# A change to a kernel

A Trainium2 kernel in raw Bass. Each change is traced through the code before it is run; then its result is given, and at the end why.

## The inputs

From the reference program:

~~~python
D_MODEL = 1024
BATCH = 1
SEQ = 512
DEPTH = 1
CHUNK = 64
Q_BLOCK = 128
EPS = 1e-6
H_A = 4
DH_A = 64
W_A = H_A * 2 * DH_A
H_B = 8
DH_B = 64
W_B = H_B * DH_B
H_I = 4
D_I = 64
TOPK_MAX = 256
N_MEM = 256
H_X = 4
DH_X = D_MODEL // H_X
N_GROUPS = 4
EXP_PER_GROUP = 8
N_EXPERTS = N_GROUPS * EXP_PER_GROUP
TOP_K_INNER = 2
D_EXPERT = 512
MOE_BLOCK = 256
IN_WIDTHS = (H_A * 2 * DH_A, H_A * 2 * DH_A, H_A * 2 * DH_A, H_B * DH_B, DH_B, DH_B, H_I * D_I, D_I, H_I)
D_IN = sum(IN_WIDTHS)
IN_SPLITS = tuple(sum(IN_WIDTHS[:i + 1]) for i in range(len(IN_WIDTHS) - 1))
kernel_name = "hybrid_diff_dsa_hiermoe_block"
_drawn_inputs = setup_inputs
def setup_inputs(seed: int = 0) -> dict:
    key = jax.random.key(seed)
    ks = jax.random.split(key, 32)
    def nrm(k, shape, scale):
        return jax.random.normal(k, shape, jnp.float32) * scale
    def gain(k, shape):
        return 1.0 + 0.02 * jax.random.normal(k, shape, jnp.float32)
    L, D = DEPTH, D_MODEL
    return {
        "x": nrm(ks[0], (BATCH, SEQ, D), 1.0),
        "mem": nrm(ks[1], (BATCH, N_MEM, D), 1.0),
        "mix_norm": gain(ks[2], (L, D)),
        "w_in": nrm(ks[3], (L, D, D_IN), D ** -0.5),
        "lam_q1": nrm(ks[4], (L, DH_A), 0.1),
        "lam_k1": nrm(ks[5], (L, DH_A), 0.1),
        "lam_q2": nrm(ks[6], (L, DH_A), 0.1),
        "lam_k2": nrm(ks[7], (L, DH_A), 0.1),
        "diff_subln": gain(ks[8], (L, 2 * DH_A)),
        "w_branch_a": nrm(ks[9], (L, W_A, D), W_A ** -0.5),
        "w_branch_b": nrm(ks[10], (L, W_B, D), W_B ** -0.5),
        "w_gate": nrm(ks[11], (L, D, 2 * D), D ** -0.5),
        "b_gate": nrm(ks[12], (L, 2 * D), 0.02),
        "w_out": nrm(ks[13], (L, D, D), D ** -0.5),
        "cross_norm": gain(ks[14], (L, D)),
        "mem_norm": gain(ks[15], (L, D)),
        "w_cq": nrm(ks[16], (L, D, D), D ** -0.5),
        "w_ckv": nrm(ks[17], (L, D, 2 * D), D ** -0.5),
        "w_co": nrm(ks[18], (L, D, D), D ** -0.5),
        "ffn_norm": gain(ks[19], (L, D)),
        "w_group": nrm(ks[20], (L, D, N_GROUPS), D ** -0.5),
        "b_group": nrm(ks[21], (L, N_GROUPS), 0.01),
        "w_router": nrm(ks[22], (L, D, N_EXPERTS), D ** -0.5),
        "b_router": nrm(ks[23], (L, N_EXPERTS), 0.01),
        "w1": nrm(ks[24], (L, N_EXPERTS, D, D_EXPERT), D ** -0.5),
        "w3": nrm(ks[25], (L, N_EXPERTS, D, D_EXPERT), D ** -0.5),
        "w2": nrm(ks[26], (L, N_EXPERTS, D_EXPERT, D), D_EXPERT ** -0.5),
        "final_norm": gain(ks[27], (D,)),
    }
def setup_inputs(seed=0):
    import zlib
    import numpy as np
    out = dict(_drawn_inputs(seed))
    spreads = {}
    factors = {'lam_q2': 2.759,
     'b_gate': 4.429,
     'cross_norm': 6.169,
     'mem_norm': 8.0,
     'b_group': 56.736,
     'b_router': 33.808,
     'final_norm': 9.706,
     'ffn_norm': 8.0}
    for name, (base, spread) in spreads.items():
        noise = np.random.default_rng([zlib.crc32(name.encode()), seed]).standard_normal(out[name].shape)
        drawn = base * np.exp(spread * noise) if base else spread * noise
        out[name] = __import__('jax').numpy.asarray(drawn.astype(out[name].dtype))
    for name, factor in factors.items():
        out[name] = (out[name] * factor).astype(out[name].dtype)
    return out
~~~

## The kernel

This version passes the check below. Parts that the changes do not touch are left out, as marked.

~~~python
import collections
import math
import concourse.bass as bass
from concourse import mybir
EPS = 1e-6
D = 1024
SEQ = 512
P = 128
KT = D // P
TT = SEQ // P
CHUNK = 64
H_A, DH_A = 4, 64
H_B, DH_B = 8, 64
# ... lines 14 to 16 left out
MT = N_MEM // P
H_X = 4
DH_X = D // H_X
# ... lines 20 to 36 left out
def build(nc, x, mem, mix_norm, w_in, lam_q1, lam_k1, lam_q2, lam_k2, diff_subln, w_branch_a, w_branch_b,
# ... lines 38 to 65 left out
    eraw = [at(f"eraw{s}", [P, 2 * WCH], f32, a) for s, a in enumerate(E_SLOTS)]
# ... lines 67 to 72 left out
    xf = at("xf", [P, TT, D], f32, R_A, 16 * KB)
    gates = at("gates", [P, 2 * KT, SEQ], f32, R_B)
    junk_raw = at("junk_raw", [P, D], f32, R_RAW, 44 * KB)
    junk_c = at("junk_c", [P, D], f32, R_C, 36 * KB)
    hn = at("hn", [P, TT, D], f32, R_B)
    qc_hi, qc_lo = (at(f"qc_{n}", [P, 2, 2, SEQ], f32r, R_B, 8 * KB * i) for i, n in enumerate(("hi", "lo")))
# ... lines 79 to 92 left out
    mrow = at("mrow", [P, MT, D], f32, R_C)
# ... lines 94 to 97 left out
    vc_hi = at("vc_hi", [P, MT, D], f32r, R_C, 32 * KB)
    vc_lo = at("vc_lo", [P, MT, D], f32r, R_RAW, 24 * KB)
    oT_hi = at("oT_hi", [P, KT, SEQ], f32r, R_C, 16 * KB)
    fT = at("fT", [P, KT, SEQ], f32, R_C, 16 * KB)
    gain_o = at("gain_o", [P, D], f32, R_C, 4 * KB)
# ... lines 103 to 112 left out
    xrow = at("xrow", [P, TT, D], f32, R_H)
    ya = at("ya", [P, TT, 512], f32, R_H)
    h = at("h", [P, TT, D], f32, R_H)
    blk = at("blk", [P, D], f32, R_C, 16 * KB)
# ... lines 117 to 121 left out
    Yh = at("Yh", [P, D], f32r, R_C)
    Yl = at("Yl", [P, D], f32r, R_C, 32 * KB)
    S = at("S", [P, SEQ], f32r, R_C, 39 * KB)
    h_hi = at("h_hi", [P, TT, D], f32r, E_SLOTS[7])
    h_lo = at("h_lo", [P, TT, D], f32r, E_SLOTS[8])
    o_rows = at("o_rows", [P, TT, D], f32, E_SLOTS[6])
# ... lines 128 to 133 left out
    spare = [at(f"spare{k}", [P, 512], f32, R_C, (28, 32, 0, 2)[k] * KB) for k in range(4)]
    slot_row = at("slot_row", [P, TOPK, SEQ], f32, R_C, 12 * KB)
    junk_t = at("junk_t", [P, D], f32, R_C, 8 * KB)
# ... lines 137 to 141 left out
    Yo = at("Yo", [BLK, D], f32, R_C, 28 * KB)
# ... lines 143 to 149 left out
    slot_i, low_i = (at(n, [P, TOPK * TT], i32, R_C, 23 * KB + 32 * i) for i, n in enumerate(("slot_i", "low_i")))
    low_f, pair_f = (at(n, [P, TOPK * TT], f32, R_C, 23 * KB + 64 + 32 * i) for i, n in enumerate(("low_f", "pair_f")))
# ... lines 152 to 185 left out
    ss = small("ss", [P, 16])
    rs = small("rs", [P, 16])
    nw = small("nw", [P, 16])
    vv = small("vv", [P, 16])
    sqr = small("sqr", [P, 16])
# ... lines 191 to 237 left out
    xrows = nc.dram_tensor("xrows", (SEQ, D), f32).ap()
    ps = [nc.alloc_psum_tensor(f"ps{b}", [P, 512], f32) for b in range(8)]
# ... lines 240 to 252 left out
        for half in (0, 1):
# ... lines 254 to 272 left out
    CH_CV = [tm_chunks(wckv, D + 512 * n) for n in (0, 1)]
# ... lines 274 to 280 left out
    for n, (_, parts) in enumerate(chunks):
# ... lines 282 to 404 left out
    steps += [("norm", "h2"), ("rank",), ("x_at",)]
    use, fills = {}, [0]
    def fill(*key):
        use[key] = (fills[0] % 8, fills[0] // 8)
# ... lines 409 to 438 left out
    bank_uses = [max([n + 1 for b, n in use.values() if b == bank] or [0]) for bank in range(8)]
    sem = nc.alloc_semaphore
# ... lines 441 to 444 left out
    spare_loaded, rows_used, gather_begun = sem("spare_loaded"), sem("rows_used"), sem("gather_begun")
# ... lines 446 to 451 left out
    n_sum, n_mean, n_root, n_out = (sem(n) for n in ("norm_sum", "norm_mean", "norm_root", "norm_out"))
# ... lines 453 to 465 left out
    comb_made, comb_added = sem("comb_made"), sem("comb_added")
    over_loaded, over_pe, over_act, over_dve = (sem(f"over_{n}") for n in ("loaded", "pe", "act", "dve"))
    xf_pooled = sem('xf_pooled')
    xf_stored, x_tab, x_found = sem("xf_stored"), sem("x_tab"), sem("x_found")
    diag_made, rows_made, gate_tab, gates_found = sem("diag_made"), sem("rows_made"), sem("gate_tab"), sem("gates_found")
    rows_spread = sem("rows_spread")
    cleared = sem("cleared")
    over_seen, over_clear, over_tab, over_chain = sem("over_seen"), sem("over_clear"), sem("over_tab"), sem("over_chain")
    over_found, over_x, over_link = sem("over_found"), sem("over_x"), sem("over_link")
    over_read = sem("over_read")
    last_loaded = [sem(f"last_loaded{i}") for i in (0, 1)]
    odd_spread, pairs_known, x_halves, x_firsts = (sem(n) for n in ("odd_spread", "pairs_known", "x_halves", "x_firsts"))
    u_half, gain_halved, out_done = (sem(n) for n in ("u_half", "gain_halved", "out_done"))
    out_scaled = [sem(f"out_scaled{t}") for t in range(TT)]
# ... lines 480 to 486 stand in the diff
        NORM_NO[name] = roots[0] + 1
        roots[0] += {"x": TT // 2, "h2": TT, "out": TT // 2}.get(name, 1)
        NORMS[name] = tiles
        OUT_UPTO[name] = sum(NORMS.values())
        SUM_UPTO[name] = sum(n for a, n in NORMS.items() if a != "ya")
    T_NO = {}
    for s in steps:
        if s[0] in ("xT", "yT", "mT", "cT") or s[0] == "av" and UNITS[s[1]][0] == "B":
            T_NO[s] = len(T_NO) + 1
    def kv(qt):
        return P * (qt + 1)
    halves = [s[1] for s in steps if s[0] == "tm" and s[3] == 0]
    def used_when(n):
        if n in halves:
# ... lines 501 to 515 left out
    SEQ_W = []
# ... lines 517 to 521 left out
    W_AT = {ec: n for n, ec in enumerate(SEQ_W)}
# ... lines 523 to 526 left out
    SPARED = SEQ_W[8]
    REFILL_ROWS = [slice(0, 1), slice(1, 2), slice(2, 4)]
    LOADS, PLACE, LAST_OF = [], {}, {}
    dmas, took = collections.Counter(), [0]
    def take(units, pieces=(None,)):
        slot, half = took[0] // 2 % NS, took[0] % 2
# ... lines 533 to 537 left out
        for i, ec in enumerate(units):
            PLACE[ec] = slot, half + i, half, 16 * dmas[slot, half]
            LAST_OF[slot, half + i] = W_AT[ec] + 1
    for e, c in SEQ_W:
        if e % 2 or c % 2:
            continue
        if (e // 2, c // 2) in HALVED:
            for unit in ((e, c), (e + 1, c), (e, c + 1), (e + 1, c + 1)):
                if unit in SEQ_W[-2:]:
                    take([unit], [slice(0, 1), slice(1, 2)])
                elif unit != SPARED:
# ... lines 549 to 554 left out
    REFILL = next(n for n, load in enumerate(LOADS) if load[-1])
# ... lines 556 to 565 left out
    LANE_BANK = [7, 3]
    LANE_AT = 8
# ... lines 568 to 573 left out
    def expert_src(e, c, n):
        v = (w1v, w3v, w2v)[c // 2]
        if c >= 4 and isinstance(e, int) and e // 2 == NPAIR - 1:
            v = w2v_last
        rows = 4 if c < 4 else 2
        k = slice(rows * (c % 2), rows * (c % 2 + n))
        if isinstance(e, int):
            return v[e, :, k]
        return v[bass.ds(e, 1), :, k].rearrange("e p k n -> (e p) k n")
    def row_tile(kk):
        return slice(kk, D, 8)
    def hidden_tile(ff, p=0):
        return slice(P * ff, P * ff + P) if p == NPAIR - 1 else slice(ff, DE, 4)
    def unit_rows(e, c, k):
        if (e, c) == SPARED:
            return spare[k][:, :]
        slot, half, _, _ = PLACE[e, c]
        return eraw[slot][:, WCH * half + 512 * k:WCH * half + 512 * k + 512]
    def place_view(slot, start, c, n):
        return eraw[slot][:, start:start + WCH * n].rearrange("p (k n) -> p k n", n=512 if c < 4 else D)
    block = nc.Block()
    with block:
        @block.sync
        def _(sp):
# ... lines 598 to 603 left out
            for i, v in enumerate((lam_q1, lam_k1, lam_q2, lam_k2)):
# ... lines 605 to 612 left out
            def load_units(n):
                slot, half, e, c, halves, rows, _ = LOADS[n]
                dst, src = place_view(slot, WCH * half, c, halves), expert_src(e, c, halves)
# ... lines 616 to 625 left out
            for s in steps:
                if s == ("norm", "h2"):
# ... lines 628 to 630 left out
                    sp.dma_start(gain_o[:, :], final_norm.partition_broadcast(P)).then_inc(gain_loaded, 16)
# ... lines 632 to 642 left out
                        load_chunk(s[1] + RING - 1)
                elif s == ("cscore", H_X - 1):
                    b, n = use["fm", CH_CQ[-1], 1]
                    sp.wait_ge(bank_full[b], n + 1)
                    load_place(0)
            for n, places in ((3, (0, 1)), (4, (2,))):
                sp.wait_ge(w_lo, [c for c in range(NCH) if c % RING in places][-1] + 1)
                load_place(n)
            sp.wait_ge(*used_when(CH_CO[1]))
            load_place(5)
            b, n = use["tm", CH_CO[1], TT - 1]
            sp.wait_ge(bank_full[b], n + 1)
            load_place(6)
            sp.wait_ge(route_exp, 1)
# ... lines 657 to 666 stand in the diff
                if n < REFILL + 4:
                    sp.wait_ge(rows_used, 2 * LOADS[n][-2].stop)
                else:
                    sp.wait_ge(e_wused, LOADS[n][-1])
                load_units(n)
            sp.wait_ge(slots_done, 1)
            n_over = sp.value_load(over_i[0:1, 0:1], min_val=0, max_val=MAX_OVER)
            for t in range(TT):
                sp.wait_ge(out_scaled[t], 1)
                sp.dma_start(out[0, P * t:P * t + P, :], o_rows[:, t, :]).then_inc(out_done, 16)
            with sp.If(n_over > 0):
                with sp.Fori(NE, n_over + NE) as i:
                    e = sp.value_load(over_i[0:1, bass.ds(i - (NE - 1), 1)], min_val=0, max_val=NE - 1)
                    sp.wait_ge(e_wused, len(SEQ_W))
                    sp.wait_ge(over_pe, i * 5 - (NE * 5 - 1))
                    for c in range(6):
                        sp.dma_start(place_view(c // 2, WCH * (c % 2), c, 1), expert_src(e, c, 1)).then_inc(over_loaded, 16)
                sp.wait_ge(out_done, 16 * TT)
                sp.wait_ge(lane_stored, 16)
                for t in range(TT):
                    sp.wait_ge(out_again, t + 1)
# ... lines 688 to 690 left out
            sp.wait_ge(lane_stored, 16)
        @block.gpsimd
        def _(pool):
            links = [0]
            def link(ins):
                links[0] += 1
                ins.then_inc(pool_chain, 1)
                pool.wait_ge(pool_chain, links[0])
# ... lines 699 to 727 left out
            def take_pair(p):
                pool.memset(blk[:, :], 0.0).then_inc(cleared, 1)
# ... lines 730 to 732 left out
                    pool.wait_ge(xf_pooled, 16)
                    pool.wait_ge(x_found, 1)
                pool.indirect_dma_start(out=blk[:, :], out_offset=None, in_=xrows,
                                        in_offset=bass.IndirectOffsetOnAxis(ap=x_at[:, p:p + 1], axis=0),
                                        bounds_check=SEQ - 1, oob_is_err=False).then_inc(blk_loaded, 16)
                if p == 0:
                    pool.memset(mark[:, :], 0.0).then_inc(gather_begun, 1)
            pool.wait_ge(onehots, 1)
            take_pair(0)
            pool.wait_ge(xt_done, 1)
            take_pair(1)
            for p in range(2, NPAIR):
                pool.wait_ge(xt_done, p)
                take_pair(p)
# ... lines 747 to 753 stand in the diff
            with pool.If(n_over > 0):
                pool.wait_ge(lane_stored, 16)
                with pool.Fori(NE, n_over + NE) as i:
                    pool.wait_ge(over_found, i - (NE - 1))
                    pool.sem_inc(over_seen, 1)
                    pool.memset(blk[0:BLK, :], 0.0).then_inc(over_clear, 1)
                    pool.wait_ge(over_clear, i - (NE - 1))
                    pool.sem_inc(over_seen, 1)
                    pool.indirect_dma_start(out=blk[0:BLK, :], out_offset=None, in_=xrows,
                                            in_offset=bass.IndirectOffsetOnAxis(ap=cur_i[:, 0:1], axis=0),
                                            bounds_check=SEQ - 1, oob_is_err=False).then_inc(over_x, 16)
        @block.scalar
        def _(act):
            def tile_of(*key):
# ... lines 768 to 775 left out
            def root(name, c, step=0):
                act.wait_ge(n_mean, NORM_NO[name] + step)
                act.activation(sqr[:, c], vv[:, c], ACT.Sqrt).then_inc(n_root, 1)
            def norm(name):
# ... lines 780 to 782 left out
                if name == "x":
                    act.wait_ge(const_done, 1)
                    act.activation(sqr[:, 15:16], ident[:, 0:1], ACT.Sqrt)
                first = SUM_UPTO[name] - NORMS[name]
                for t in range(NORMS[name]):
                    if first + t:
                        act.wait_ge(n_sum, first + t)
                    if name == "x":
                        act.wait_ge(x_loaded[t], 16)
                    act.activation(junk_raw[:, :], src[:, t, :], ACT.Square, accum_out=ss[:, t:t + 1]).then_inc(n_sum, 1)
# ... lines 793 to 801 left out
            for s in steps:
                kind = s[0]
                if kind == "cols":
# ... lines 805 to 807 left out
                    act.activation(cols[:, 40:41], p[:, 40:41], ACT.Copy, scale=1.0 - LAMBDA_INIT).then_inc(freed(*s), 1)
# ... lines 809 to 811 left out
                elif kind == "norm":
                    if s[1] != "h2":
                        norm(s[1])
                elif kind == "co":
                    t = s[1]
                    if t == 0:
                        act.activation(sqr[:, 15:16], ident[:, 0:1], ACT.Sqrt)
                        act.wait_ge(const_done, 2)
                        act.activation(odd_b[:, :, :], odd_e[:, :].unsqueeze(1).to_broadcast([P, TT, NE]), ACT.Copy,
                                       scale=0.5 / P).then_inc(odd_spread, 1)
                    act.wait_ge(n_sum, SUM_UPTO["h1"] + t)
                    copied("tm", CH_CO[1], t)
                    act.activation(junk_c[:, :], h[:, t, :], ACT.Square, accum_out=ss[:, t:t + 1]).then_inc(n_sum, 1)
                elif kind == "hv":
                    t = s[1]
                    act.wait_ge(n_mean, NORM_NO["h2"] + t)
                    act.activation(sqr[:, t:t + 1], vv[:, t:t + 1], ACT.Sqrt).then_inc(n_root, 1)
# ... lines 829 to 831 left out
                elif kind == "hx":
                    t = s[1]
                    act.wait_ge(h2_rooted, t + 1)
                    act.activation(xf[:, t, :], h[:, t, :], ACT.Copy, scale=rs[:, t:t + 1]).then_inc(n_out, 1)
                    if t != 1:
                        store_row(t)
                elif kind == "h1sum":
                    t = s[1]
                    act.wait_ge(n_sum, SUM_UPTO["h1"] - TT + t)
                    for n in CH_WO:
                        copied("tm", n, t)
                    act.activation(junk_raw[:, :], h[:, t, :], ACT.Square, accum_out=ss[:, t:t + 1]).then_inc(n_sum, 1)
# ... lines 844 to 852 left out
                elif kind in ("xT", "mT", "cT"):
# ... lines 854 to 859 left out
                    act.activation(dst[:, k, :], p[:, 0:ncol], ACT.Copy,
                                   scale=cols[:, g0 + k:g0 + k + 1]).then_inc(act_hi, 1)
                elif kind == "yT":
                    j = s[2]
                    act.activation(yaT_hi[:, j, :], tile_of(*s)[:, :], ACT.Copy, scale=cols[:, 40:41]).then_inc(act_hi, 1)
# ... lines 865 to 868 left out
                elif kind == "fm":
# ... lines 870 to 880 left out
                    elif n in CH_QA:
                        act.activation(qaT[:, 2 * CH_QA.index(n) + j, :], p[:, :], ACT.Copy,
                                       scale=DH_A ** -0.5).then_inc(freed(*s), 1)
                    elif n in CH_KA:
                        act.activation(kaT[:, 2 * CH_KA.index(n) + j, :], p[:, :], ACT.Copy).then_inc(freed(*s), 1)
                    elif n in CH_QB:
                        act.activation(qbT[:, 2 * CH_QB.index(n) + j, :], p[:, :], ACT.Copy,
                                       scale=DH_B ** -0.5).then_inc(freed(*s), 1)
# ... lines 889 to 894 left out
                    elif n in CH_CQ:
# ... lines 896 to 898 left out
                        act.activation(qc_hi[:, hx % 2, j, :], p[:, :], ACT.Copy, scale=DH_X ** -0.5).then_inc(qc_high, 1)
                elif kind == "vbwi":
                    act.activation(vbwi[:, :], tile_of(*s)[0:DH_B + H_I, :], ACT.Copy).then_inc(freed(*s), 1)
                elif kind == "vbwiT":
                    p = tile_of(*s)[:, 0:TT * 68].rearrange("p (t n) -> p t n", n=68)
                    act.activation(wi[:, :, :], p[:, :, 64:68], ACT.Copy, scale=H_I ** -0.5 * D_I ** -0.5)
# ... lines 905 to 929 left out
                elif kind == "fin" and UNITS[s[1]][0] == "B":
# ... lines 931 to 933 left out
                    for m in (0, 1):
                        b = sbuf[u % 3][m][:, 0:kv(qt)]
                        ins = act.activation(b, b, ACT.Copy, scale=rsum[:, u % 3, m:m + 1])
# ... lines 937 to 946 left out
                elif kind == "av":
                    u = s[1]
                    br, qt, j = UNITS[u]
                    if br == "A":
                        p = tile_of(*s)
                        act.activation(p[:, P:2 * P], p[:, 0:P], ACT.Square, scale=rsum[:, u % 3, 0:1],
                                       accum_out=ss[:, H_A * qt + j:H_A * qt + j + 1])
                        act.activation(ya[:, qt, P * j:P * j + P], tile_of(*s)[:, 0:P], ACT.Copy,
                                       scale=rsum[:, u % 3, 0:1]).then_inc(freed(*s), 1)
# ... lines 956 to 993 left out
            act.activation(by_p[:, :, :], one_pair[:, :, :], ACT.Copy, scale=p_col[:, 0:1])
            for t in range(TT):
                ins = act.activation(by_tile[:, t::TT, :], one_pair[:, t::TT, :], ACT.Copy, scale=float(P * t - NONE_AT))
# ... lines 997 to 999 left out
            def rows_kept(p):
# ... lines 1001 to 1007 left out
                for k in range(4):
                    ins = act.activation(XT[p % 2][:, k, :], ps[0][:, P * k:P * k + P], ACT.Copy, scale=gain_x[:, k:k + 1])
# ... lines 1010 to 1018 left out
            def last_hidden(half):
                p = NPAIR - 1
                act.wait_ge(turned, p + half + 1)
                act.wait_ge(e_wused, both_used(p - 1, 5))
                act.activation(HT[:, 2 * half:2 * half + 2, :],
                               ps[U_BANK[half]][:, 0:2 * P].rearrange("p (f n) -> p f n", n=P),
                               ACT.Copy).then_inc(ht_kept, 1)
# ... lines 1026 to 1035 left out
            act.activation(gain_o[:, :], gain_o[:, :], ACT.Copy, scale=-0.5).then_inc(gain_halved, 1)
            for p in range(NPAIR):
# ... lines 1038 to 1050 left out
                    rows_kept(p + 1)
                if p == 0:
                    for k, bank in enumerate((3, 6)):
                        act.wait_ge(rows_made, k + 1)
                        act.activation(slot_row[:, k, :], ps[bank][:, :], ACT.Copy).then_inc(rows_spread, 1)
            n_over = act.value_load(over_i[0:1, 0:1], min_val=0, max_val=MAX_OVER)
            def high_rows(n):
                c = slice(512 * n, 512 * n + 512)
                act.activation(h_hi[:, :, c], h[:, :, c], ACT.Copy).then_inc(h_high, 1)
            def squares(t):
                act.wait_ge(n_sum, SUM_UPTO["h2"] + t)
                act.activation(o_rows[:, TT - 1, :], h[:, t, :], ACT.Square, accum_out=ss[:, t:t + 1]).then_inc(n_sum, 1)
            act.activation(sqr[:, 15:16], ident[:, 0:1], ACT.Sqrt)
            act.wait_ge(comb_added, NC * (NPAIR - 1))
            act.wait_ge(e_wused, both_used(NPAIR - 2, 5))
# ... lines 1066 to 1076 stand in the diff
            for n, bank in enumerate(LANE_BANK):
                act.wait_ge(lane_made, n + 1)
                act.activation(junk_t[:, 512 * n:512 * n + 512], ps[bank][:, :], ACT.Square,
# ... lines 1080 to 1085 stand in the diff
                    for k in range(KT):
                        ins = act.activation(XTo[:, k, :], ps[7 * (k // 4)][:, BLK * (k % 4):BLK * (k % 4) + BLK],
                                             ACT.Copy, scale=gain_x[:, k:k + 1])
                    ins.then_inc(over_act, 1)
                    act.wait_ge(over_pe, i * 5 - (NE * 5 - 3))
                    act.activation(Gs_o[0:BLK, :], ps[1][0:BLK, :], ACT.Copy)
                    act.activation(Us_o[0:BLK, :], ps[2][0:BLK, :], ACT.Copy).then_inc(over_act, 1)
                    act.wait_ge(over_pe, i * 5 - (NE * 5 - 4))
                    act.activation(sg_o[:, :, :], ps[3][:, 0:4 * BLK].rearrange("p (f n) -> p f n", n=BLK),
                                   ACT.Sigmoid).then_inc(over_act, 1)
                    act.wait_ge(over_pe, i * 5 - (NE * 5 - 5))
                    for n in (0, 1):
                        ins = act.activation(Yo[:, 512 * n:512 * n + 512], ps[4 + n][0:BLK, :], ACT.Copy, scale=cur_f[:, 1:2])
                    ins.then_inc(over_act, 1)
                act.activation(sqr[:, 15:16], ident[:, 0:1], ACT.Sqrt)
                for t in range(TT):
                    act.wait_ge(comb_added, NC * (NPAIR - 1) + LAST_COMB.index((t, 1)) + 1)
                    act.wait_ge(n_sum, SUM_UPTO["h2"] + TT + t)
                    act.activation(junk_t[:, :], h[:, t, :], ACT.Square, accum_out=ss[:, t:t + 1]).then_inc(n_sum, 1)
# ... lines 1105 to 1107 left out
        def _(dve):
            links = [0]
            def link(ins):
                links[0] += 1
                ins.then_inc(dve_chain, 1)
                dve.wait_ge(dve_chain, links[0])
# ... lines 1114 to 1122 left out
            def inverse_root(name, n, c, step=0):
                v, r, w = vv[:, c], rs[:, c], nw[:, c]
                if name != "x" and step == 0:
                    dve.wait_ge(n_out, OUT_UPTO[name] - NORMS[name])
                dve.tensor_scalar(v, ss[:, c], 1.0 / n, EPS, ALU.mult, ALU.add).then_inc(n_mean, 1)
                dve.wait_ge(n_root, NORM_NO[name] + step)
                link(dve.reciprocal(r, sqr[:, c]))
# ... lines 1130 to 1133 left out
            def norm(name):
                if name == "x":
                    for step in (0, 1):
                        dve.wait_ge(n_sum, 2 * step + 2)
                        inverse_root(name, D, slice(2 * step, 2 * step + 2), step)
                        for t in (2 * step, 2 * step + 1):
                            dve.tensor_scalar(xrow[:, t, :], xrow[:, t, :], rs[:, t:t + 1], None, ALU.mult).then_inc(n_out, 1)
                    return
                dve.wait_ge(n_sum, SUM_UPTO[name])
                inverse_root(name, D, slice(0, NORMS[name]))
                for t in range(NORMS[name]):
                    r = rs[:, t:t + 1]
                    dve.tensor_scalar(mrow[:, t, :], mrow[:, t, :], r, None, ALU.mult).then_inc(n_out, 1)
            def norm_of_tile(name, t):
                dve.wait_ge(n_sum, SUM_UPTO[name] - TT + t + 1)
                inverse_root(name, D, slice(t, t + 1), t)
                dve.scalar_tensor_tensor(h[:, t, :], h[:, t, :], rs[:, t:t + 1], gain_o[:, :],
                                         ALU.mult, ALU.mult).then_inc(n_out, 1)
            for s in steps:
                kind = s[0]
                if kind == "norm" and s[1] != "h2":
# ... lines 1155 to 1165 left out
                elif kind == "h1root":
                    dve.wait_ge(n_sum, SUM_UPTO["h1"])
                    inverse_root("h1", D, slice(0, TT))
                elif kind == "h1scale":
                    t = s[1]
                    dve.tensor_scalar(hn[:, t, :], h[:, t, :], rs[:, t:t + 1], None, ALU.mult).then_inc(n_out, 1)
# ... lines 1172 to 1225 left out
                elif kind == "fin":
# ... lines 1227 to 1231 left out
                    if br == "A":
                        link(dve.reciprocal(rsum[:, u % 3, 0:2], ssum[:, u % 3, 0:2]))
# ... lines 1234 to 1237 left out
                    else:
                        dve.reciprocal(rsum[:, u % 3, 0:2], ssum[:, u % 3, 0:2]).then_inc(sum_inverted, 1)
# ... lines 1240 to 1247 left out
                elif kind == "yanorm":
# ... lines 1249 to 1251 left out
                    dve.tensor_tensor(y, y, rs[:, 0:16].unsqueeze(2).to_broadcast([P, 16, P]), ALU.mult).then_inc(n_out, 1)
# ... lines 1253 to 1283 left out
                elif kind == "hv":
# ... lines 1285 to 1287 left out
                    dve.wait_ge(n_sum, SUM_UPTO["h2"] - TT + t + 1)
                    dve.tensor_scalar(vv[:, t:t + 1], ss[:, t:t + 1], 1.0 / D, EPS, ALU.mult, ALU.add).then_inc(n_mean, 1)
# ... lines 1290 to 1292 left out
                elif kind == "hc":
                    t = s[1]
                    r, w = rs[:, t:t + 1], nw[:, t:t + 1]
                    dve.wait_ge(n_mean, NORM_NO["h2"] + t)
                    dve.wait_ge(n_root, NORM_NO["h2"] + t)
                    link(dve.reciprocal(r, sqr[:, t:t + 1]))
                    link(dve.tensor_tensor(w, r, r, ALU.mult))
                    link(dve.tensor_tensor(w, w, vv[:, t:t + 1], ALU.mult))
# ... lines 1301 to 1342 left out
                elif kind == "cfin":
# ... lines 1344 to 1346 left out
                    link(dve.reciprocal(rsum[:, hx % 2, 0:TT], ssum[:, hx % 2, 0:TT]))
# ... lines 1348 to 1357 left out
            for half, ts in enumerate((range(TT - 1), [TT - 1])):
                p = tile_of("logits", half)
                for t in ts:
                    ins = dve.scalar_tensor_tensor(r_log[:, t, :], p[:, (NG + NE) * t:(NG + NE) * (t + 1)], rs[:, t:t + 1],
# ... lines 1362 to 1417 left out
            link(dve.reciprocal(g12[:, 0, :], r_gsum))
# ... lines 1419 to 1481 left out
            def add_one(no, t, n, bank):
                dve.wait_ge(comb_made, no + 1)
                if no >= NC:
                    dve.wait_ge(comb_added, no + 1 - NC // 2)
                v = h[:, t, 512 * n:512 * n + 512]
                dve.tensor_tensor(v, ps[bank][:, :], v, ALU.add).then_inc(comb_added, 1)
            def add_half(p, half):
                for j in range(NC // 2 * half, NC // 2 * (half + 1)):
                    add_one(NC * p + j, *COMB[j], comb_bank(p, j))
            def lane_tokens():
                link(dve.tensor_copy(lane_tok[:, :], x_at[:, NPAIR - 1:NPAIR]))
                dve.tensor_scalar(lane_diag[:, :], ident[:, :], lane_tok[:, 0:1], None, ALU.mult).then_inc(lane_spread, 1)
                link(dve.tensor_scalar(tok_at[:, :], tile_col[:, 0:TT], p_col[:, 0:1], float(NONE_AT), ALU.add, ALU.add))
            def lane_tables():
                dve.wait_ge(lane_row, 1)
                tokens = ps[LANE_BANK[0]][:, 0:P]
# ... lines 1498 to 1503 stand in the diff
                dve.tensor_tensor(h_lo[:, :, c], h[:, :, c], h_hi[:, :, c].bitcast(f32), ALU.subtract).then_inc(h_low, 1)
            def body(p):
                if p == NPAIR - 1:
                    dve.wait_ge(e_wused, both_used(p - 1, 3))
                    lane_tokens()
                    rest(p - 1)
                    add_half(p - 1, 0)
                dve.wait_ge(sg_done, p + 1)
                dve.tensor_tensor(gg[:, :], ps[1][:, :], sg[:, :], ALU.mult).then_inc(gg_done, 1)
                if 0 < p < NPAIR - 1:
                    rest(p - 1)
                if p + 1 < NPAIR:
                    rows_kept(p + 1)
                if 0 < p < NPAIR - 1:
                    add_half(p - 1, 0)
                if p and p != NPAIR - 2:
                    add_half(p - 1, 1)
                if p == NPAIR - 1:
                    lane_tables()
                dve.wait_ge(gg_done, p + 1)
                if p:
                    dve.wait_ge(turned, p)
                else:
                    dve.wait_ge(rows_made, TOPK)
                if p < NPAIR - 1:
                    dve.wait_ge(e_wused, both_used(p, 3))
# ... lines 1530 to 1541 stand in the diff
                if p == NPAIR - 2:
                    add_half(p - 1, 1)
                if p < NPAIR - 1:
                    owned(p)
            rows_kept(0)
            rest_of_tables()
            dve.wait_ge(gates_found, 1)
            dve.tensor_copy(pair_gates[:, :], ps[GATE_BANK][:, 0:NE // 2])
            link(dve.tensor_copy(lane_col[:, :], ps[GATE_BANK][:, NE // 2:NE // 2 + 1]))
            link(dve.tensor_scalar(pair_slots[:, :], pairs[:, 0:NE // 2], lane_col[:, 0:1], None, ALU.add))
            for p in range(NPAIR):
# ... lines 1553 to 1599 stand in the diff
                def far_link(ins):
                    far_links[0] += 1
                    ins.then_inc(over_chain, 1)
                    dve.wait_ge(over_chain, far_links[0])
                dve.wait_ge(comb_added, NC * (NPAIR - 1))
                far_link(dve.memset(count_o[:, :], -1.0))
                far_link(dve.tensor_scalar(c_o[:, :], lane_col[0:BLK, :], float(BLK * NE - BLK), None, ALU.add))
                wide = [P, TOPK * TT, NOQ]
                far_link(dve.tensor_copy(slot_i[:, :], slot_f[:, :]))
                far_link(dve.tensor_scalar(low_i[:, :], slot_i[:, :], 2 * BLK - 1, None, ALU.bitwise_and))
                far_link(dve.tensor_copy(low_f[:, :], low_i[:, :]))
                far_link(dve.tensor_tensor(pair_f[:, :], slot_f[:, :], low_f[:, :], ALU.subtract))
                far_link(dve.tensor_tensor(far_pair[:, :, :], pairs[:, NE // 2:].unsqueeze(1).to_broadcast(wide),
                                           pair_f[:, :].unsqueeze(2).to_broadcast(wide), ALU.is_equal))
                pair_hots(far_pair, [(far_p, None), (far_tile, tile_col)] + list(zip(far_gate, gate_part)))
# ... lines 1615 to 1618 left out
                with dve.Fori(NE, n_over + NE) as i:
# ... lines 1620 to 1639 left out
                    for (t, n), bank in zip(LAST_COMB, LAST_BANK):
                        v = h[:, t, 512 * n:512 * n + 512]
                        ins = dve.tensor_tensor(v, ps[bank][:, :], v, ALU.add)
# ... lines 1643 to 1646 left out
                for step in (0, 1):
                    mean(step, TT)
                    dve.wait_ge(n_mean, NORM_NO["out"] + 2 + step)
                    dve.wait_ge(n_root, NORM_NO["out"] + 2 + step)
                    r, w, v, q = (a[:, 2 * step:2 * step + 2] for a in (rs, nw, vv, sqr))
                    far_link(dve.reciprocal(r, q))
# ... lines 1653 to 1655 left out
                    for t in (2 * step, 2 * step + 1):
                        dve.scalar_tensor_tensor(h[:, t, :], h[:, t, :], rs[:, t:t + 1], gain_o[:, :],
                                                 ALU.mult, ALU.mult).then_inc(out_again, 1)
        @block.tensor
        def _(pe):
# ... lines 1661 to 1683 left out
            def stay_awake(n):
                for _ in range(n):
                    pe.matmul(ps[IDLE_BANK][:, 0:256], ident[:, :], gain_o[:, 0:256], start=True, stop=True)
            for s in steps:
# ... lines 1688 to 1777 left out
                elif kind == "tm":
# ... lines 1779 to 1789 left out
                    tiles = MT if what[:2] == "vc" else TT
                    passes = [(range(tiles), range(4))]
                    if what == "co0":
                        passes = [(range(tiles), (0, 1)), (range(tiles), (2, 3))] if half else [(range(tiles - 1), range(4))]
# ... lines 1794 to 1968 left out
            def transpose_rows(p):
# ... lines 1970 to 1972 left out
                for k in range(KT):
                    ins = pe.transpose(ps[7 * (k // 4)][:, P * (k % 4):P * (k % 4) + P], blk[:, row_tile(k)], ident[:, :])
# ... lines 1975 to 1977 left out
            def loaded(p, c):
                for e in (2 * p, 2 * p + 1):
                    if (e, c) == SPARED:
                        pe.wait_ge(spare_loaded, 64)
                    else:
                        slot, _, first, upto = PLACE[e, c]
                        pe.wait_ge(e_loaded[slot][first], upto)
# ... lines 1985 to 2042 left out
                        ins = pe.matmul(ps[4 + n][rows, :], HT[:, ff, rows], unit_rows(2 * p + m, c, 2 * f + n),
                                        start=(ff == 0), stop=(ff == 3))
                        if (n, ff, m) == (0, 3, 1):
                            ins.then_inc(y_half, 1)
                        if (n, f) == (1, 1):
                            ins.then_inc(e_wused, 1)
            def combine(t, n, bank):
                o = ps[bank][:, :]
                c = slice(512 * n, 512 * n + 512)
                pe.matmul(o, S[:, P * t:P * t + P], Yh[:, c], start=True, stop=False)
                pe.matmul(o, S[:, P * t:P * t + P], Yl[:, c], start=False, stop=True).then_inc(comb_made, 1)
            def combine_half(p, half):
                pe.wait_ge(s_done, 2 * p + 2)
                pe.wait_ge(yl_kept, 2 * p + 2)
                for j in range(NC // 2 * half, NC // 2 * (half + 1)):
# ... lines 2058 to 2068 stand in the diff
                if p == NPAIR - 1:
                    pe.wait_ge(xt_kept, 2 * p + 1)
                    turn_hidden(p - 1)
                    down(p - 1, 4)
                    down(p - 1, 5)
                    pe.wait_ge(comb_added, NC * (p - 1))
                    up(p, 0)
                    combine_half(p - 1, 0)
                    up(p, 1)
                    pe.wait_ge(lane_spread, 1)
                    pe.matmul(ps[LANE_BANK[0]][:, 0:P], ones_f[:, :], lane_diag[:, :], start=True, stop=True).then_inc(lane_row, 1)
                    combine_half(p - 1, 1)
                    last_up(2)
                    last_up(3)
                    turn_last(0)
                    own_rows(0)
# ... lines 2085 to 2095 left out
                else:
# ... lines 2097 to 2103 left out
                    for k, bank in enumerate((3, 6)):
                        pe.wait_ge(diag_made, k + 1)
                        pe.matmul(ps[bank][:, :], ones_f[:, :], diag[k][:, :, :], start=True, stop=True).then_inc(rows_made, 1)
# ... lines 2107 to 2117 left out
                up(p, 3, (0, 1))
                combine_half(p - 1, 1)
                up(p, 3, (2, 3))
            for b in range(8):
                if bank_uses[b] and b != use["x_at",][0]:
                    pe.wait_ge(bank_free[b], bank_uses[b])
            pe.wait_ge(x_found, 1)
            pe.wait_ge(gate_tab, 1)
            o = ps[GATE_BANK]
            pair_table(o[:, 0:NE // 2], one_lane, slice(0, P), by_gate)
            pe.matmul(o[:, NE // 2:NE // 2 + 1], lane[:, :], ident[:, 0:1], start=True, stop=True).then_inc(gates_found, 1)
            stay_awake(2)
            transpose_rows(0)
            for p in range(NPAIR):
                body(p)
# ... lines 2133 to 2146 stand in the diff
                    for half in (0, 1):
                        c = NOQ * (2 * k + half)
                        ins = pair_table(ps[0][0:BLK, c:c + NOQ], lane_o, slice(BLK * half, BLK * half + BLK), v)
                ins.then_inc(over_tab, 1)
                with pe.Fori(NE, n_over + NE) as i:
                    pe.wait_ge(over_loaded, i * 96 - (NE * 96 - 96))
                    pe.wait_ge(over_x, i * 16 - (NE * 16 - 16))
                    for k in range(KT):
                        ins = pe.matmul(ps[7 * (k // 4)][:, BLK * (k % 4):BLK * (k % 4) + BLK], blk[0:BLK, row_tile(k)],
                                        ident[0:BLK, 0:BLK], start=True, stop=True)
                    ins.then_inc(over_pe, 1)
                    pe.wait_ge(over_act, i * 4 - (NE * 4 - 1))
                    for m in (0, 1):
                        for k in range(KT):
                            ins = pe.matmul(ps[1 + m][0:BLK, :], XTo[:, k, :], eraw[m][:, 512 * k:512 * k + 512],
# ... lines 2162 to 2164 left out
                    for src, bank in ((Gs_o, 3), (Us_o, 6)):
                        for f in range(4):
                            ins = pe.matmul(ps[bank][:, BLK * f:BLK * f + BLK], src[0:BLK, hidden_tile(f)],
# ... lines 2168 to 2170 left out
                    for ff in range(4):
                        for n in (0, 1):
                            ins = pe.matmul(ps[4 + n][0:BLK, :], HTo[:, ff, :],
                                            eraw[2][:, D * ff + 512 * n:D * ff + 512 * n + 512],
# ... lines 2175 to 2178 left out
                    for (t, n), bank in zip(LAST_COMB, LAST_BANK):
                        ins = pe.matmul(ps[bank][:, :], S_o[:, P * t:P * t + P], Yo[:, 512 * n:512 * n + 512],
# ... lines 2181 to 2186 left out
                for j, (t, n) in enumerate(LAST_COMB):
# ... lines 2188 to 2192 left out
def kernel(**inputs):
# ... lines 2194 to 2202 left out
    out = nc.dram_tensor("out", (1, SEQ, D), mybir.dt.float32, kind="ExternalOutput").ap()
    build(nc, out=out, **args)
    return run_bass_kernel_spmd(nc, [arrays], core_ids=[0]).results[0]["out"]
~~~

## The check

Each version is built for the chip and then run in the instruction-level simulator with its race detector on. The run must end, and the outputs must be finite and agree with the reference within bounds. A version can fail by a data race, a semaphore race, a deadlock, NaN or inf, wrong values, a read of memory that it has not written, or a refusal by the build. The simulator fills memory that was never written with NaN and refuses most reads of bytes that still belong to an earlier tile.

## Change 1, to the kernel above

~~~diff
--- before.py
+++ after.py
@@ -480,7 +480,7 @@
     h_high, h_low = sem("h_high"), sem("h_low")
     lane_spread, lane_row, lanes_known = sem("lane_spread"), sem("lane_row"), sem("lanes_known")
     lane_made, lane_sum, lane_mean, lane_root = (sem(f"lane_{n}") for n in ("made", "sum", "mean", "root"))
-    lane_scaled, lane_stored, out_again = sem("lane_scaled"), sem("lane_stored"), sem("out_again")
+    lane_rooted, lane_scaled, lane_stored, out_again = (sem(n) for n in ("lane_rooted", "lane_scaled", "lane_stored", "out_again"))
     NORMS, SUM_UPTO, OUT_UPTO, NORM_NO = {}, {}, {}, {}
     roots = [0]
     for name, tiles in (("x", TT), ("ya", 1), ("mem", MT), ("h1", TT), ("h2", TT), ("out", TT)):
@@ -657,10 +657,12 @@
             load_place(7)
             b, n = use["logits", 1]
             sp.wait_ge(bank_full[b], n + 1)
+            for k in (0, 1):
+                sp.dma_start(spare[k][:, :], expert_src(*SPARED, 1)[:, k]).then_inc(spare_loaded, 16)
             sp.wait_ge(xf_stored, 16 * (TT - 1))
             sp.wait_ge(xf_pooled, 16)
             sp.wait_ge(gather_begun, 1)
-            for k in range(4):
+            for k in (2, 3):
                 sp.dma_start(spare[k][:, :], expert_src(*SPARED, 1)[:, k]).then_inc(spare_loaded, 16)
             load_place(NS - 1)
             for n in range(REFILL, len(LOADS)):
@@ -747,7 +749,7 @@
             pool.wait_ge(slots_done, 1)
             n_over = pool.value_load(over_i[0:1, 0:1], min_val=0, max_val=MAX_OVER)
             pool.wait_ge(out_done, 16 * TT)
-            pool.wait_ge(lane_scaled, 1)
+            pool.wait_ge(lane_scaled, 2)
             pool.indirect_dma_start(out=out[0], out_offset=bass.IndirectOffsetOnAxis(ap=x_at[:, NPAIR - 1:NPAIR], axis=0),
                                     in_=blk[:, :], in_offset=None,
                                     bounds_check=SEQ - 1, oob_is_err=False).then_inc(lane_stored, 16)
@@ -1066,11 +1068,11 @@
             high_rows(0)
             squares(0)
             squares(1)
-            last_hidden(0)
-            last_hidden(1)
             root("out", slice(0, 2), 0)
             high_rows(1)
+            last_hidden(0)
             squares(2)
+            last_hidden(1)
             squares(3)
             root("out", slice(2, 4), 1)
             output(NPAIR - 1)
@@ -1080,6 +1082,8 @@
                                accum_out=ss[:, LANE_AT + n:LANE_AT + n + 1]).then_inc(lane_sum, 1)
             act.wait_ge(lane_mean, 1)
             act.activation(sqr[:, LANE_AT:LANE_AT + 1], vv[:, LANE_AT:LANE_AT + 1], ACT.Sqrt).then_inc(lane_root, 1)
+            act.wait_ge(lane_rooted, 1)
+            act.activation(blk[:, 0:512], blk[:, 0:512], ACT.Copy, scale=rs[:, LANE_AT:LANE_AT + 1]).then_inc(lane_scaled, 1)
             with act.If(n_over > 0):
                 with act.Fori(NE, n_over + NE) as i:
                     act.wait_ge(over_pe, i * 5 - (NE * 5 - 2))
@@ -1498,6 +1502,19 @@
                 for t in range(TT):
                     dve.tensor_scalar(St[:, t, :], tokens, tok_at[:, t:t + 1], None, ALU.is_equal)
                 dve.tensor_scalar(twin[:, :], tokens, lane_tok[:, 0:1], None, ALU.is_equal).then_inc(lanes_known, 1)
+            def mean(step, first=0):
+                c = slice(2 * step, 2 * step + 2)
+                dve.wait_ge(n_sum, SUM_UPTO["h2"] + first + 2 * step + 2)
+                dve.tensor_scalar(vv[:, c], ss[:, c], 1.0 / D, EPS, ALU.mult, ALU.add).then_inc(n_mean, 1)
+            def minus_two_roots(step):
+                c = slice(2 * step, 2 * step + 2)
+                r, w = rs[:, c], nw[:, c]
+                dve.wait_ge(n_mean, NORM_NO["out"] + step)
+                dve.wait_ge(n_root, NORM_NO["out"] + step)
+                link(dve.reciprocal(r, sqr[:, c]))
+                link(dve.tensor_tensor(w, r, r, ALU.mult))
+                link(dve.tensor_tensor(w, w, vv[:, c], ALU.mult))
+                link(dve.scalar_tensor_tensor(r, w, -3.0, r, ALU.add, ALU.mult))
             def low_rows(n):
                 dve.wait_ge(h_high, n + 1)
                 c = slice(512 * n, 512 * n + 512)
@@ -1530,12 +1547,14 @@
                     dve.scalar_tensor_tensor(Hs[:, :], gg[:, :], pair_gates[:, p:p + 1], ps[2][:, :],
                                              ALU.mult, ALU.mult).then_inc(h_done, 1)
                 else:
+                    low_rows(0)
                     for half, bank in enumerate(U_BANK):
                         c = slice(DE // 2 * half, DE // 2 * half + DE // 2)
                         if half == 0:
                             dve.wait_ge(u_half, 1)
                         else:
-                            low_rows(0)
+                            mean(0)
+                            minus_two_roots(0)
                             dve.wait_ge(e_wused, both_used(p, 3))
                         dve.scalar_tensor_tensor(Hs[:, c], gg[:, c], pair_gates[:, p:p + 1], ps[bank][:, 0:DE // 2],
                                                  ALU.mult, ALU.mult).then_inc(h_done, 1)
@@ -1553,47 +1572,39 @@
                 if p == NPAIR - 1:
                     n_over = dve.value_load(over_i[0:1, 0:1], min_val=0, max_val=MAX_OVER)
                 body(p)
-            def mean(step, first=0):
-                c = slice(2 * step, 2 * step + 2)
-                dve.wait_ge(n_sum, SUM_UPTO["h2"] + first + 2 * step + 2)
-                dve.tensor_scalar(vv[:, c], ss[:, c], 1.0 / D, EPS, ALU.mult, ALU.add).then_inc(n_mean, 1)
-            def roots_of(c):
-                r, w = rs[:, c], nw[:, c]
-                link(dve.reciprocal(r, sqr[:, c]))
-                link(dve.tensor_tensor(w, r, r, ALU.mult))
-                link(dve.tensor_tensor(w, w, vv[:, c], ALU.mult))
-                link(dve.scalar_tensor_tensor(r, w, -3.0, r, ALU.add, ALU.mult))
-            def minus_two_roots(step, first=0):
-                dve.wait_ge(n_mean, NORM_NO["out"] + first + step)
-                dve.wait_ge(n_root, NORM_NO["out"] + first + step)
-                roots_of(slice(2 * step, 2 * step + 2))
             def scaled(t):
                 dve.scalar_tensor_tensor(o_rows[:, t, :], h[:, t, :], rs[:, t:t + 1], gain_o[:, :],
                                          ALU.mult, ALU.mult).then_inc(out_scaled[t], 1)
-            mean(0)
             dve.wait_ge(gain_halved, 1)
-            minus_two_roots(0)
             scaled(0)
             scaled(1)
             low_rows(1)
             mean(1)
             minus_two_roots(1)
             scaled(2)
+            scaled(3)
             rest(NPAIR - 1)
-            scaled(3)
+            def gained(n):
+                half = slice(512 * n, 512 * n + 512)
+                dve.wait_ge(lane_made, n + 1)
+                dve.tensor_tensor(blk[:, half], ps[LANE_BANK[n]][:, :], gain_o[:, half], ALU.mult)
             c = slice(LANE_AT, LANE_AT + 1)
+            gained(0)
             dve.wait_ge(lane_sum, 1)
             link(dve.tensor_scalar(vv[:, c], ss[:, c], 1.0 / D, EPS, ALU.mult, ALU.add))
+            gained(1)
             dve.wait_ge(lane_sum, 2)
             dve.scalar_tensor_tensor(vv[:, c], ss[:, LANE_AT + 1:LANE_AT + 2], 1.0 / D, vv[:, c],
                                      ALU.mult, ALU.add).then_inc(lane_mean, 1)
             dve.wait_ge(lane_mean, 1)
             dve.wait_ge(lane_root, 1)
-            roots_of(c)
-            for n, bank in enumerate(LANE_BANK):
-                half = slice(512 * n, 512 * n + 512)
-                ins = dve.scalar_tensor_tensor(blk[:, half], ps[bank][:, :], rs[:, c], gain_o[:, half], ALU.mult, ALU.mult)
-            ins.then_inc(lane_scaled, 1)
+            r, w = rs[:, c], nw[:, c]
+            link(dve.reciprocal(r, sqr[:, c]))
+            link(dve.tensor_tensor(w, r, r, ALU.mult))
+            link(dve.tensor_tensor(w, w, vv[:, c], ALU.mult))
+            dve.scalar_tensor_tensor(r, w, -3.0, r, ALU.add, ALU.mult).then_inc(lane_rooted, 1)
+            dve.wait_ge(lane_rooted, 1)
+            dve.tensor_scalar(blk[:, 512:1024], blk[:, 512:1024], rs[:, c], None, ALU.mult).then_inc(lane_scaled, 1)
             with dve.If(n_over > 0):
                 owned(NPAIR - 1)
                 far_links = [0]
@@ -2058,11 +2069,11 @@
                     if half and comb_bank(p, j) == COMB_BANK[j]:
                         pe.wait_ge(comb_added, NC * p + j - NC // 2 + 1)
                     combine(*COMB[j], comb_bank(p, j))
-            def own_rows(n):
+            def own_rows(n, tiles=range(TT)):
                 c = slice(512 * n, 512 * n + 512)
                 pe.wait_ge(lanes_known, 1)
                 pe.wait_ge(h_low, n + 1)
-                for t in range(TT):
+                for t in tiles:
                     for part in (h_hi, h_lo):
                         pe.matmul(ps[LANE_BANK[n]][:, :], St[:, t, :], part[:, t, c], start=(t == 0 and part is h_hi), stop=False)
             def body(p):
@@ -2133,14 +2144,14 @@
             n_over = pe.value_load(over_i[0:1, 0:1], min_val=0, max_val=MAX_OVER)
             down(NPAIR - 1, 4)
             down(NPAIR - 1, 5)
-            own_rows(1)
             for n, bank in enumerate(LANE_BANK):
+                own_rows(1, (2 * n, 2 * n + 1))
                 pe.wait_ge(yl_kept, 2 * (NPAIR - 1) + n + 1)
                 c = slice(512 * n, 512 * n + 512)
                 pe.matmul(ps[bank][:, :], twin[:, :], Yh[:, c], start=False, stop=False)
                 pe.matmul(ps[bank][:, :], twin[:, :], Yl[:, c], start=False, stop=True).then_inc(lane_made, 1)
             with pe.If(n_over > 0):
-                pe.wait_ge(lane_scaled, 1)
+                pe.wait_ge(lane_scaled, 2)
                 pe.sem_inc(over_pe, 1)
                 pe.wait_ge(over_tab, 1)
                 for k, v in enumerate(((far_p, far_tile), far_gate)):
~~~

### Trace

1. The hunks, in order.
- Semaphores: `lane_rooted` is added.
- Sync: loads of `spare[0]`, `spare[1]` move ahead of the waits on `xf_stored`, `xf_pooled`, `gather_begun`; `spare[2]`, `spare[3]` stay behind them. `spare_loaded` still totals 64.
- Pool: the scatter from `blk` waits for `lane_scaled` 2.
- ScalarE: `last_hidden(0)`, `last_hidden(1)` move behind `root("out", ..., 0)` and `high_rows(1)`.
- ScalarE: new wait on `lane_rooted`, in-place scaling of `blk[:, 0:512]`, increment of `lane_scaled`.
- VectorE: `mean` and `minus_two_roots` are defined earlier; `roots_of` goes.
- VectorE, last `body`: `low_rows(0)` moves before the half loop; `mean(0)`, `minus_two_roots(0)` enter half 1.
- VectorE tail: `scaled(3)` before `rest`; new `gained(n)` reads `ps[7]`, `ps[3]` and writes `blk`; scaling of `blk[:, 512:1024]`.
- TensorE: `own_rows` takes `tiles`; `own_rows(1, ...)` is split over the lane loop; the overflow branch waits for `lane_scaled` 2.

2. Do the early `spare` loads land on live bytes? A `spare[k]` holds 512 × 4 B = 2 KiB per partition, so `spare[0]` covers R_C 28 to 30 KiB and `spare[1]` 32 to 34 KiB. `fT` at 16 KiB with `[P, KT, SEQ]` f32 spans 8 × 512 × 4 = 16 KiB, so 16 to 32 KiB, and it overlaps `spare[0]`. The loads still follow `sp.wait_ge(bank_full[b], n + 1)` for `use["logits", 1]`. That closes the overlap if the logits matmuls are the last readers of `fT`; those lines are left out. `xf` lies in R_A, and `blk` spans R_C 16 to 20 KiB, so neither is touched. `Yl` at 32 KiB belongs to the expert phase, later in both versions. No fault shows in the printed lines.

3. Does the new ScalarE order close a cycle with VectorE? ScalarE now runs `high_rows(0)`, `squares(0)`, `squares(1)`, then `root`, which waits `n_mean >= NORM_NO["out"]`. With roots x 2, ya 1, mem 1, h1 1, h2 4, `NORM_NO["out"]` = 10. Nine increments come before, and `mean(0)` gives the tenth. VectorE in the last body runs `low_rows(0)` (needs `h_high` 1, the first ScalarE item), half 0 (`u_half`), then `mean(0)` (`n_sum >= SUM_UPTO["h2"] + 2`, from `squares(1)`), then waits `n_root` 10. None of these needs `last_hidden`, provided `u_half` comes from `last_up`, which precedes `turn_last(0)`; the body of `last_up` is left out. `last_hidden(0)` waits `turned >= NPAIR`, fed by `turn_last(0)` after half 0. `last_hidden(1)` follows half 1, which follows `minus_two_roots(0)`, and its root was issued earlier. `mean(1)` needs `squares(3)`, behind `last_hidden(1)`, and VectorE has finished half 1 by then. The chain is acyclic.

4. `squares(t)` dumps into `o_rows[:, 3, :]`, which `scaled(3)` writes. `mean(1)` waits `n_sum >= SUM_UPTO["h2"] + 4`, the completion of `squares(3)`, and `scaled(3)` follows it, so the earlier position is safe. `rs[:, 0:2]` is written under `link` before `scaled(0)`, and `dve.wait_ge(gain_halved, 1)` still precedes the first use of `gain_o` in the tail.

5. TensorE lane loop, by hand. n = 0: `own_rows(1, (0, 1))` writes `ps[3]`, with `start` at t = 0 on `h_hi`; then two `twin` matmuls finish `ps[7]` and `lane_made` becomes 1. n = 1: `own_rows(1, (2, 3))` adds into `ps[3]` with `start=False`, the `twin` matmuls finish it and `lane_made` becomes 2. The matmuls on bank 7 between have `start=False` and address another bank, so the written-bits of bank 3 stay set and the sum is complete. `h_low` 2 comes from `low_rows(1)`, ahead of `rest(NPAIR - 1)` on VectorE, so the earlier wait is met.

6. Who reads `ps[7]` once `lane_made` reaches 1? ScalarE:
`act.wait_ge(lane_made, n + 1)` then `act.activation(junk_t[...], ps[bank][:, :], ACT.Square, accum_out=...).then_inc(lane_sum, 1)`.
VectorE, new, in `gained(0)`:
`dve.wait_ge(lane_made, n + 1)` then `dve.tensor_tensor(blk[:, half], ps[LANE_BANK[n]][:, :], gain_o[:, half], ALU.mult)`.
With n = 0 both read all 128 partitions of bank 7, released by the same semaphore value.

7. Does any line order the two reads? `gained(0)` stands before `dve.wait_ge(lane_sum, 1)`, so VectorE does not wait for the Square. On ScalarE the Square waits on `lane_made` alone; the item just before it is `output(NPAIR - 1)`, and `gained` carries no increment that ScalarE could wait on. In the old code the VectorE reads of both banks came after `lane_sum` 2, `lane_mean` and `lane_root`; that ordering went with the removed loop. The Trainium skill, "PSUM — Partial Sum Buffer", states that two engines on the same bank and quadrant at once raise a collision error, reads against reads included, and that colliding readers mostly get wrong data. So this pair is an unordered PSUM bank conflict.

8. The same for n = 1. `gained(1)` comes after `lane_sum` 1 and before `dve.wait_ge(lane_sum, 2)`. It waits `lane_made` 2, exactly as the second Square does, and both read bank 3. This is a second conflict of the same kind, later in time.

9. The new scaling of `blk`. ScalarE reads and writes `blk[:, 0:512]` after `lane_rooted` 1. `gained(0)` has no increment of its own, but the `link` calls after it and the increment of `lane_rooted` lie later on the VectorE queue. The Trainium skill, "VectorE: DVE Perf Modes", states that a semaphore or one intervening VectorE operation removes the stale read, and several of both stand between. For `blk[:, 512:1024]`, `gained(1)` is followed by the `lane_mean` wait, three links and `dve.wait_ge(lane_rooted, 1)`. The two engines touch disjoint SBUF halves and both only read `rs[:, 8]`.

10. Semaphore counts. `lane_scaled` gets one increment from each engine; Pool and TensorE wait for 2, the full count, so the arrival order is immaterial. `lane_rooted` has one increment and two waiters at 1. TensorE's later writes to banks 7 and 3 in the overflow branch follow `lane_scaled` 2, after all four reads.

11. Values and operands. The result is `ps * gain_o * rs`, with `gain_o` at -0.5 times the gain and `rs` at minus twice the inverse root, the same product as before. `tensor_tensor` has one PSUM input, which is legal. The earlier readers of `blk` are the transposes of the last pair, long before `lane_made`.

12. Weighing. The waits form no cycle, the counts agree and the arithmetic is unchanged. The overlap of `spare[0]` with `fT` rests on unprinted lines and appears covered by the `bank_full` wait. The reads of bank 7 by the ScalarE Square and by `gained(0)` lack an ordering on every schedule, and bank 3 repeats it. The forecast is a PSUM bank conflict reported as a data race, first on `ps[7]`.

Verdict before the run: it fails with a data race (chance of passing: 10 in 100).

### Result

The version failed with a data race.

~~~text
PsumBankConflict: PSUM bank conflict (core 0): Activation READ(ps7) and the earlier DVE READ(ps7) both use PSUM bank 7, partitions 0-31, and nothing orders them: the earlier instruction is DVE instruction #902 and engine Activation is only synchronized with DVE instructions through #900.
Prior Instruction I-4321 : DVE TensorTensor wait:S[lane_made]>=1 out=[dt.float32@blk_113_set:[[1024, 128], [1, 512]]] in=[dt.float32@ps7_set:[[512, 128], [1, 512]], dt.float32@gain_o_101_set:[[1024, 128], [1, 512]]] op=AluOpType.mult 
Current Instruction I-2137 : ACT Activation wait:S[lane_made]>=1 out=[dt.float32@junk_t_138_set:[[1024, 128], [1, 512]], dt.float32@ss_195_set+8:[[16, 128], [1, 1]]] in=[dt.float32@ps7_set:[[512, 128], [1, 512]], 0, 1, 0] func=ActivationFunctionType.Square  update:S[lane_sum]++1
~~~

## Trying a fix

Steps 6 and 7 found this fault: I-4321 is `gained(0)`, DVE #902; I-2137 is the Square on `ps7`, synchronized through #900 only. Step 8's bank 3 pair repeats it. Each `gained(n)` must wait for its Square's `lane_sum`.

~~~diff
--- before.py
+++ after.py
@@ -1587,5 +1587,5 @@
             def gained(n):
                 half = slice(512 * n, 512 * n + 512)
-                dve.wait_ge(lane_made, n + 1)
+                dve.wait_ge(lane_sum, n + 1)
                 dve.tensor_tensor(blk[:, half], ps[LANE_BANK[n]][:, :], gain_o[:, half], ALU.mult)
             c = slice(LANE_AT, LANE_AT + 1)
~~~

Each Square waits for `lane_made` and raises `lane_sum` on completion, so `gained(n)` then follows both the matmuls and the Square on its bank. `gained(0)` may still run beside the second Square, on another bank. Neither Square waits for VectorE, so no cycle arises, and no count changes. The remaining risk is a second fault hidden behind this one, in the moved `last_hidden` calls, the early `spare` loads or the overflow branch, which rest partly on left-out lines. Chance of passing: 85 in 100.

The patched version passed the check.

The pass confirms that `lane_sum` orders each pair of reads; the patch was not run on a chip. Bank 3 was not tested alone. The patch cures the fault and gives up the overlap of `gained(1)` with ScalarE: placed behind the `lane_mean` increment, it could run beside the root. The words "must wait" are too strong, since the Square could wait for `gained(n)` instead. The words "Neither Square waits for VectorE" are false: `lane_made` follows `h_low`, which VectorE raises. That work stands ahead of `gained(0)` on the VectorE queue, so it closes no cycle.

## Why change 1 failed

The Trainium skill, "PSUM — Partial Sum Buffer", has two engines collide on one bank and quadrant even when both only read. Before the change, `dve.wait_ge(lane_sum, 2)` put both VectorE reads behind both Squares. On a chip the harm comes whenever the two reads overlap in time: that page reports status 1004 and mostly wrong data for colliding readers.

The trace in hindsight. The forecast was right, and steps 6 and 7 decided it. Step 9 cites a rule that was measured for a read after a write on VectorE itself; it covers `blk[:, 512:1024]`, while the ScalarE read of `blk[:, 0:512]` rests on `act.wait_ge(lane_rooted, 1)`. Step 12 says that the arithmetic is unchanged, but `gain_o` is now multiplied in before `rs`, so the rounding can differ; only the exact product is the same. The recounts hold: `NORM_NO["out"]` = 2 + 1 + 1 + 1 + 4 + 1 = 10, and `fT` spans 16 to 32 KiB.

Step 2 names `fT`, but the printed `oT_hi` at 16 to 32 KiB also overlaps `spare[0]`, and `vc_hi` at 32 to 40 KiB overlaps `spare[1]`. Step 2 rested on left-out readers of `fT`, step 3 on the left-out `last_up`, step 7 on the left-out `output`, step 11 on left-out waits in `transpose_rows`. The patched version keeps those lines and passed the check. Whether that run entered the overflow branch, `n_over > 0`, is not shown.

To carry over. When a change moves an access to a PSUM bank, list the other engines' accesses to the same bank and quadrant, reads included, and check that a chain of waits orders each pair that could overlap. Two accesses that both wait for the same producer count are not ordered against each other by it.
